# A change to a kernel

A Trainium2 kernel in raw Bass. Each change is traced through the code before it is run; then its result is given, and at the end why.

## The inputs

From the reference program:

~~~python
D_MODEL = 1024
BATCH = 1
SEQ = 256
DEPTH = 1
N_META = 16
EPS = 1e-6
SB_HEADS = 8
SB_HEAD_DIM = D_MODEL // 16
SB_WIDTH = SB_HEADS * SB_HEAD_DIM
SB_BLOCK = 128
GLA_HEADS = 4
GLA_DV = D_MODEL // 8
GLA_DK = GLA_DV // 2
GLA_WIDTH = GLA_HEADS * GLA_DV
GLA_KW = GLA_HEADS * GLA_DK
GLA_GATE_RANK = 16
GLA_TAU = 16.0
GLA_CHUNK = 64
MIX_WIDTH = SB_WIDTH + GLA_WIDTH
IN_SPLITS = [SB_WIDTH, SB_WIDTH, SB_WIDTH, GLA_KW, GLA_KW, GLA_WIDTH, GLA_WIDTH, GLA_GATE_RANK]
IN_COLS = sum(IN_SPLITS)
PEER_HEADS = 8
PEER_NKEYS = 128
PEER_TOPK = 16
PEER_QDIM = 128
PEER_HALF = PEER_QDIM // 2
N_EXPERTS = PEER_NKEYS * PEER_NKEYS
PEER_BLOCK = 256
N_HEADS = 8
HEAD_DIM = 128
ATTN_WIDTH = N_HEADS * HEAD_DIM
N_IDX_HEADS = 8
IDX_DIM = 64
TOPK_MAX = 256
CONV_WIDTH = D_MODEL
CONV_K = 3
D_FF = ((8 * D_MODEL // 3 + 255) // 256) * 256
Q_BLOCK = 128
IDX_SCALE = (N_IDX_HEADS ** -0.5) * (IDX_DIM ** -0.5)
PROJ_WIDTH = int(sum(_PROJ_SIZES))
_drawn_inputs = setup_inputs
def setup_inputs(seed=0):
    out = dict(first_inputs(seed))
    for name, value in second_inputs(seed + 1).items():
        if name != "x":
            out[name + "_2"] = value
    return out
def setup_inputs(seed=0):
    import zlib
    import numpy as np
    out = dict(_drawn_inputs(seed))
    spreads = {}
    factors = {'norm_ffn_g_2': 4.068, 'norm_final_g_2': 2.824}
    for name, (base, spread) in spreads.items():
        noise = np.random.default_rng([zlib.crc32(name.encode()), seed]).standard_normal(out[name].shape)
        drawn = base * np.exp(spread * noise) if base else spread * noise
        out[name] = __import__('jax').numpy.asarray(drawn.astype(out[name].dtype))
    for name, factor in factors.items():
        out[name] = (out[name] * factor).astype(out[name].dtype)
    return out
~~~

## The kernel

This version passes the check below. Parts that the changes do not touch are left out, as marked.

~~~python
import math
from contextlib import ExitStack
import numpy as np
import concourse.bass as bass
from concourse import mybir
F32 = mybir.dt.float32
F32R = mybir.dt.float32r
BF16 = mybir.dt.bfloat16
U32 = mybir.dt.uint32
ALU = mybir.AluOpType
ACT = mybir.ActivationFunctionType
AX = mybir.AxisListType
P = 128
D = 1024
C = D // P
META = 16
REAL = 256
T = META + REAL
EPS = 1e-6
SB_HEADS, SB_DIM = 8, 64
GLA_HEADS, GLA_DK, GLA_DV = 4, 64, 128
GLA_RANK, GLA_TAU = 16, 16.0
SUB = 16
SUBS = REAL // SUB
KEY_BUFS = 4
CLAMP = 40.0
PH, NKEYS, TOPK = 8, 128, 16
CHAINS = 2 * PH
SLOTS = CHAINS * TOPK
ROW = 2 * D
ROWS = 8
DIAGS = 4
SPREAD = TOPK + 8 * (TOPK - 1)
HEADS, HEAD_DIM = 8, 128
IDX_HEADS, IDX_DIM = 8, 64
# ... lines 36 to 38 left out
D_FF = ((8 * D // 3 + 255) // 256) * 256
# ... lines 40 to 42 left out
COLS = 128
# ... lines 44 to 46 left out
def stages():
# ... lines 48 to 51 left out
    first, at = {}, 0
    for name, n in counts:
        first[name] = at
        at += n
    return first, dict(counts), at
# ... lines 57 to 64 stand in the diff
SMALL_COLS = _at
KEYS_COLS = PH * NKEYS
KIWI_COLS = C * (2 * IDX_DIM + IDX_HEADS)
TILE0 = {}
_at = 0
for _name, _n in (("w_in_features", 16), ("w_in_values", 12), ("w_out", 8), ("w_peer_q", 8),
                  ("w_in_2_features", 44), ("w_in_2_values", 12),
                  ("w_in_2_gates", 16), ("w_conv_out_2", 8), ("w_attn_out_2", 8), ("w_out_2", 8), ("w_gate_up_2", 2 * FF)):
# ... lines 73 to 79 stand in the diff
        def sem(name):
            return ctx.enter_context(nc.semaphore(name))
        ps = ctx.enter_context(nc.psum_tensor("ps", [P, 8, 512], F32))
        work = sb("work", [P, NKEYS * REAL])
        ring = sb("ring", [P, RING, BLOCK])
        res = sb("res", [P, C, T])
        w_hi = sb("w_hi", [P, RING, BLOCK], F32R)
        w_lo = sb("w_lo", [P, RING, BLOCK], F32R)
        x_hi = sb("x_hi", [P, C * T], F32R)
        x_lo = sb("x_lo", [P, C * T], F32R)
        small = sb("small", [P, SMALL_COLS])
        ones = sb("ones", [P, P])
        eps = sb("eps", [P, 1])
# ... lines 93 to 98 stand in the diff
            return x[:, 0:C * n].rearrange("p (c t) -> p c t", c=C)
        x_parts = {n: (tokens_of(x_hi, n), tokens_of(x_lo, n)) for n in (T, REAL)}
        def view(name):
# ... lines 102 to 108 stand in the diff
            at, parts = 0, {}
            for name, n in sizes:
                parts[name] = work[:, at:at + n]
                if offsets is not None:
# ... lines 113 to 147 left out
        base = ROWS * ROW
        route = {}
        for name, n in (("qp", PH * REAL), ("sc", CHAINS * 2 * NKEYS), ("v", 2 * TOPK), ("cand", SPREAD),
                        ("tv", SLOTS), ("gate", SLOTS), ("sum", CHAINS), ("rsum", CHAINS), ("ix", 2 * TOPK),
# ... lines 152 to 161 stand in the diff
        expert = route["expert"].bitcast(U32)
        two = carve([("feat2", 60 * T), ("v2", 3 * D), ("kidup", T), ("wi", 16), ("score", 2 * T),
                     ("rel", 2 * T), ("selb", 2 * T), ("top8", 16), ("vis", 144), ("lm", 2 * T), ("pr", 2 * T),
                     ("stat", 4 * 16), ("pT", 2 * W), ("ya", C * REAL), ("yc", C * REAL),
# ... lines 166 to 175 left out
        ya = two["ya"].rearrange("p (c t) -> p c t", c=C)
# ... lines 177 to 182 left out
        outT = ffa["outT"].rearrange("p (c t) -> p c t", c=C)
        sq_late = work[:, NKEYS * REAL - C * T:]
        landed = [sem(f"landed{i}") for i in range(RING)]
        block_begun, w_hi_ready, w_lo_ready = sem("block_begun"), sem("w_hi_ready"), sem("w_lo_ready")
        x_hi_ready, x_lo_ready = sem("x_hi_ready"), sem("x_lo_ready")
        keys_landed, kiwi_landed = sem("keys_landed"), sem("kiwi_landed")
# ... lines 189 to 191 left out
        vec_step, act_step, pool_step = sem("vec_step"), sem("act_step"), sem("pool_step")
        tile_ready = sem("tile_ready")
        tile_taken = [sem(f"tile_taken{i}") for i in range(BANKS)]
        squares_ready, folded, sum_ready, root_ready, normed = (
# ... lines 196 to 199 left out
        kbd_ready, z0_ready, z_ready, z_taken, soft_ready, sp_ready, s_ready, d_ready, a_ready = (
            sem(n) for n in ("kbd_ready", "z0_ready", "z_ready", "z_taken", "soft_ready", "sp_ready",
                             "s_ready", "d_ready", "a_ready"))
        vbd_ready, sb_out_ready, sb_mixed, pe_used_sp = (
            sem(n) for n in ("vbd_ready", "sb_out_ready", "sb_mixed", "pe_used_sp"))
        z0_taken, qbd_zeroed = sem("z0_taken"), sem("qbd_zeroed")
        head_sq, head_sum, head_logged, head_rooted = (
            sem(n) for n in ("head_sq", "head_sum", "head_logged", "head_rooted"))
        q_exp_in, q_exp, q_decayed, k_exp, k_decayed, k_used = (
            sem(n) for n in ("q_exp_in", "q_exp", "q_decayed", "k_exp", "k_decayed", "k_used"))
        gla_masked, gla_meta_taken, gla_out_ready, silu_ready, gla_mixed = (
            sem(n) for n in ("gla_masked", "gla_meta_taken", "gla_out_ready", "silu_ready", "gla_mixed"))
        residual, meta_values_ready = sem("residual"), sem("meta_values_ready")
        key_scores_ready, key_scores_taken, tops_shifted, tops_exp, experts_chosen, gates_ready = (
            sem(n) for n in ("key_scores_ready", "key_scores_taken", "tops_shifted", "tops_exp",
                             "experts_chosen", "gates_ready"))
# ... lines 216 to 223 stand in the diff
            sem(n) for n in ("logits_ready", "masked_ready", "probs_ready", "probs_scaled",
                             "probs_turned", "turned_taken"))
        attn_ready, attn_taken, conv_ready, sigmoid_ready, conv_gated, mixed_ready = (
            sem(n) for n in ("attn_ready", "attn_taken", "conv_ready", "sigmoid_ready", "conv_gated",
                             "mixed_ready"))
        vis_ready = sem("vis_ready")
        X_MIX = 3
        X_CONV, X_ATTN, X_MIXED, X_FFN = X_MIX + 1, X_MIX + 2, X_MIX + 3, X_MIX + 4
        HIDDEN0 = 2 * (X_FFN + 1)
        def split_hi(act, b, turn=None):
# ... lines 234 to 239 left out
            nc.scalar.activation(w_hi[:, k, :], ring[:, k, :], ACT.Copy).then_inc(w_hi_ready, 1)
# ... lines 241 to 247 left out
        def operand_hi(act, n, src, ready, value, each=1, halves=(0, 1)):
            tokens = src.shape[2]
            for half in halves:
                if ready is not None:
                    act.wait_ge(ready, value + each * half)
                c = slice(4 * half, 4 * half + 4)
                nc.scalar.activation(x_parts[tokens][0][:, c, :], src[:, c, :], ACT.Copy).then_inc(x_hi_ready, 1)
        def operand_lo(dve, n, src, halves=(0, 1)):
            tokens = src.shape[2]
            for half in halves:
                dve.wait_ge(x_hi_ready, 2 * n + half + 1)
                c = slice(4 * half, 4 * half + 4)
                nc.vector.tensor_tensor(x_parts[tokens][1][:, c, :], src[:, c, :],
                                        x_parts[tokens][0][:, c, :].bitcast(F32),
                                        ALU.subtract).then_inc(x_lo_ready, 1)
# ... lines 263 to 268 left out
            eng.wait_ge(tile_taken[g % BANKS], g // BANKS + 1)
        def tiles_are_taken(eng, g):
# ... lines 271 to 277 stand in the diff
        @block.sync
        def _(sp):
            for piece in range(4):
                sp.dma_start(res[:, 2 * piece:2 * piece + 2, :].rearrange("p c t -> p (c t)"),
                             x_dram[:, 2 * T * piece:2 * T * (piece + 1)]).then_inc(x_landed[piece], 16)
            sp.dma_start(small[:, :], small_dram).then_inc(small_landed, 16)
# ... lines 284 to 289 stand in the diff
                    sp.dma_start(ring[:, k, :], stream[i * RING + k]).then_inc(landed[k], 16)
            for b in range(BLOCKS // RING * RING, BLOCKS):
# ... lines 292 to 298 stand in the diff
        @block.gpsimd
        def _(pool):
            g = nc.gpsimd
            for tile, value in ((ones[:, :], 1.0), (eps[:, :], EPS), (one["ones_t"], 1.0), (zeros[:, :], 0.0), (ident[:, :], 0.0),
# ... lines 303 to 334 left out
            for n in range(SLOTS):
                if n % TOPK == 0:
                    pool.wait_ge(experts_chosen, n // TOPK + 1)
                if n >= ROWS:
                    pool.wait_ge(row_used, n - ROWS + 1)
                g.indirect_dma_start(
# ... lines 341 to 347 stand in the diff
                            pattern=[[-1, META + P]], channel_multiplier=1).then_inc(vis_ready, 1)
            pool.wait_ge(sigmoid_ready, 1)
            for n in range(C):
                tile_is_taken(pool, TILE0["w_conv_out_2"] + n)
                g.tensor_tensor(yco[:, n, :], yco[:, n, :], feat2[:, GB + n, META:],
                                ALU.mult).then_inc(conv_gated, 1)
# ... lines 354 to 356 left out
        def _(pe):
            mm = nc.tensor.matmul
            def norm(k, tokens):
                pe.wait_ge(folded, k + 1)
                mm(ps[:, norm_bank(k), 0:tokens], ones[:, 0:P], var[:, 0:tokens], start=True,
                   stop=True).then_inc(sum_ready, 1)
            def parts_ready(b, turn=0):
                pe.wait_ge(w_lo_ready, turn * RING + (b + 1))
            def column_block(b, g, tokens, turn=0, tile_turn=None, owed=False, operand=None):
# ... lines 366 to 371 left out
                for n, (c, part) in enumerate(products):
# ... lines 373 to 376 left out
                    last = mm(out, w[:, k, c * P:(c + 1) * P], x[:, c, :], start=n == 0, stop=n == 3 * C - 1)
# ... lines 378 to 380 left out
            def columns(name, tokens, operand, owed=False):
                b0, g0, n = FIRST[name], TILE0[name], COUNT[name]
# ... lines 383 to 521 left out
            for j in range(2):
                last = mm(ps[:, 4 + j, :], ones[:, 0:P], one["sqh"][:, 512 * j:512 * j + 512],
# ... lines 524 to 530 left out
            def turn_tokens(t, bank):
                for c in range(C):
                    last = nc.tensor.transpose(ps[:, bank + c // 4, P * (c % 4):P * (c % 4) + P],
                                               xn2[:, c, P * t:P * t + P], ident[:, :])
                last.then_inc(x_turned, 1)
            def key_scores(h):
# ... lines 537 to 539 left out
                for half in range(2):
                    rows = slice(64 * half, 64 * half + 64)
                    for t in range(2):
                        at = REAL * (h % 2) + P * t
                        last = mm(ps[:, 4 + half, at:at + P], qp[rows, h, t * P:t * P + P],
                                  keys_w[rows, h, :], start=True, stop=True)
                last.then_inc(key_scores_ready, 1)
            pe.wait_ge(normed, 4)
            turn_tokens(0, 6)
            b0, g0 = FIRST["w_peer_q"], TILE0["w_peer_q"]
# ... lines 550 to 553 left out
                else:
                    key_scores(h - 1)
            key_scores(PH - 1)
# ... lines 557 to 582 stand in the diff
            xh4, xl4 = x_hi[:, 0:RING * REAL], x_lo[:, 0:RING * REAL]
            def row_block(b, turn=0, n=0):
                parts_ready(b, turn)
                pe.wait_ge(x_lo_ready, turn * RING + (n + 1))
                k = b % RING
                xh, xl = xh4[:, k * REAL:(k + 1) * REAL], xl4[:, k * REAL:(k + 1) * REAL]
                for n, (w, x) in enumerate([(w_hi, xh), (w_hi, xl), (w_lo, xh)]):
                    for m in range(C):
                        i = mm(ps[:, 4 + m // 2, 256 * (m % 2):256 * (m % 2) + 256], w[:, k, m * P:(m + 1) * P],
                               x, start=False, stop=True, skip_group_check=True)
                        if n == m == 0:
                            i.then_inc(block_begun, 1)
# ... lines 595 to 607 stand in the diff
                for c in range(C):
                    last = mm(ps[:, 5, 8 * t:8 * t + 8], xn[:, c, META + P * t:META + P * t + P],
                              kiwi_w[:, c, P:P + IDX_HEADS], start=c == 0, stop=c == C - 1)
            last.then_inc(kiwi_ready, 1)
            for n in range(16):
# ... lines 613 to 621 left out
                rows = slice(64 * (h % 2), 64 * (h % 2) + 64)
# ... lines 623 to 635 left out
            def attention_turn(n):
# ... lines 637 to 643 left out
                for c in range(t + 1):
                    last = nc.tensor.transpose(turned[:, P * (c + 1):P * (c + 2)],
                                               p[:, META + P * c:META + P * (c + 1)], ident[:, :])
                last.then_inc(probs_turned, 1)
            def attention_values(n):
# ... lines 649 to 653 left out
                cols = slice(P * h, P * h + P)
                mm(o, v2[0:META, 0, cols], pT[0:META, n % 2, 0:P], start=True, stop=False)
                for c in range(t + 1):
                    last = mm(o, v2[:, 1 + c, cols], pT[:, n % 2, P * (c + 1):P * (c + 2)], start=False,
                              stop=c == t)
                last.then_inc(attn_ready, 1)
            b0, g0 = FIRST["w_in_2_gates"], TILE0["w_in_2_gates"]
# ... lines 661 to 675 left out
                    attention_scores(n + 1)
            for n in range(2, 8):
# ... lines 678 to 684 stand in the diff
            with pe.Fori(0, turns) as i:
                for k in range(RING):
                    row_block(b0 + k, i, HIDDEN0 + k)
# ... lines 688 to 694 stand in the diff
            steps = [0]
            def link(ins):
                steps[0] += 1
                ins.then_inc(act_step, 1)
                act.wait_ge(act_step, steps[0])
            def square(src, sq, piece):
                c = slice(2 * piece, 2 * piece + 2)
                a(sq[:, c, :], src[:, c, :], ACT.Square).then_inc(squares_ready, 1)
# ... lines 703 to 709 stand in the diff
                act.wait_ge(tile_ready, turn + g + 1)
                a(out, bank_of(g)[0:rows, 0:tokens], ACT.Copy).then_inc(tile_taken[g % BANKS], 1)
            def ahead(b, turn=None):
                split_hi(act, b + LEAD, turn)
# ... lines 714 to 719 left out
            for piece in range(4):
                act.wait_ge(x_landed[piece], 16)
# ... lines 722 to 819 left out
            def top_exp(c):
                act.wait_ge(tops_shifted, c + 1)
                g = route["gate"][:, TOPK * c:TOPK * c + TOPK]
                a(g, g, ACT.Exp, accum_out=route["sum"][:, c:c + 1]).then_inc(tops_exp, 1)
            def coefficient(n):
                act.wait_ge(dotted, n + 1)
# ... lines 826 to 828 left out
                link(a(route["coef"][:, n:n + 1], route["gelu"][:, n:n + 1], ACT.Copy,
                       scale=route["gate"][:, n:n + 1]))
                if n >= DIAGS:
# ... lines 832 to 844 stand in the diff
            nc.scalar.preload_act_table_set("gelu_and_others")
            for n in range(SLOTS):
                c, s = n // TOPK, n % TOPK
                coefficient(n)
# ... lines 849 to 874 stand in the diff
            a(two["kidup"], ps[:, 4, 0:T], ACT.Copy).then_inc(kiwi_taken, 1)
            a(two["wi"], ps[:, 5, 0:16], ACT.Copy, scale=IDX_SCALE).then_inc(kiwi_taken, 1)
# ... lines 877 to 886 left out
            def probs(n):
# ... lines 888 to 891 left out
                a(pr[:, n % 2, 0:seen], lm[:, n % 2, 0:seen], ACT.Exp, bias=stat[:, 16 + n:17 + n],
                  accum_out=stat[:, 32 + n:33 + n]).then_inc(probs_ready, 1)
# ... lines 894 to 932 left out
            act.wait_ge(tile_ready, TILE0["w_out_2"])
            operand_hi(act, X_MIXED, ya, mixed_ready, 1)
            for n in range(8):
                ahead(FIRST["w_out_2"] + n)
                if n % 2:
# ... lines 938 to 945 stand in the diff
                for k in range(RING):
                    ahead(b0 + k, t)
                    if k < 2:
                        g = g0 + k
# ... lines 950 to 956 left out
            def row_operand(src, b, turn=None):
                ahead(b, turn)
                k = b % RING
                a(x_hi[:, k * REAL:(k + 1) * REAL], src, ACT.Copy).then_inc(x_hi_ready, 1)
            tiles_are_taken(act, g0 + 2 * FF)
            b0 = FIRST["w_down_2"]
            with act.Fori(0, FF // RING) as i:
                for k in range(RING):
                    row_operand(hidden[:, i * RING + k, :], b0 + k, i)
            for n in range(FF // RING * RING, FF):
                row_operand(hidden[:, n, :], b0 + n)
# ... lines 968 to 974 stand in the diff
            steps = [0]
            def link(ins):
                steps[0] += 1
                ins.then_inc(vec_step, 1)
# ... lines 979 to 985 stand in the diff
                if piece == 3:
# ... lines 987 to 993 stand in the diff
                        fold(k, sq, piece)
                for half in range(2):
                    c = slice(4 * half, 4 * half + 4)
                    link(tt(dst[:, c, :], src[:, c, :], small[:, at + 4 * half:at + 4 * half + 4].unsqueeze(2)
                            .broadcast_to([P, 4, n]), ALU.mult))
                dve.wait_ge(root_ready, k + 1)
                for half in range(2):
                    c = slice(4 * half, 4 * half + 4)
                    tt(dst[:, c, :], dst[:, c, :], rstd[:, 0:n].unsqueeze(1).broadcast_to([P, 4, n]),
                       ALU.mult).then_inc(normed, 1)
            def take(g, out, tokens, turn=0, rows=P):
                dve.wait_ge(tile_ready, turn + g + 1)
                v.tensor_copy(out, bank_of(g)[0:rows, 0:tokens]).then_inc(tile_taken[g % BANKS], 1)
            def ahead(b, turn=None):
                split_lo(dve, b + LEAD, turn)
# ... lines 1009 to 1130 left out
            def add_tiles(name, norm_id, sq):
                for n in range(8):
                    ahead(FIRST[name] + n)
                    g = TILE0[name] + n
                    dve.wait_ge(tile_ready, g + 1)
                    tt(res[:, n, META:], res[:, n, META:], bank_of(g)[:, 0:REAL], ALU.add).then_inc(
                        tile_taken[g % BANKS], 1)
                    if n % 2 == 0 and n:
                        fold(norm_id, sq, n // 2 - 1)
                fold(norm_id, sq, 3)
# ... lines 1141 to 1151 left out
            def settled():
                dve.wait_ge(vec_step, steps[0])
            def mark(ins):
                steps[0] += 1
                ins.then_inc(vec_step, 1)
# ... lines 1157 to 1225 left out
            def dot(n):
# ... lines 1227 to 1230 left out
                if n >= 2:
                    dve.wait_ge(dotted, n - 1)
                bank = (6, 0)[t]
                v.tensor_tensor_reduce(
                    R["product"][:, D * (n % 2):D * (n % 2) + D], gathered[:, n % ROWS, 0:D],
                    ps[:, bank:bank + 2, :].rearrange("p b n -> p (b n)"), 1.0, 0.0, ALU.mult, ALU.add,
                    R["dot"][:, n:n + 1]).then_inc(dotted, 1)
# ... lines 1238 to 1241 left out
                        route_step(0, step)
            for step in range(STEPS):
                route_step(1, step)
# ... lines 1245 to 1259 stand in the diff
                if c + 2 < CHAINS:
                    for step in ((0, 1), (2, 3))[s] if s < 2 else (s + 2,):
# ... lines 1262 to 1285 stand in the diff
            for t in range(2):
                seen = META + P * (t + 1)
                for h in range(IDX_HEADS):
# ... lines 1289 to 1293 left out
                    ts(out, ps[:, 4 + n % 2, 0:seen], 0.0, two["wi"][:, n:n + 1], ALU.max,
                       ALU.mult).then_inc(idx_taken, 1)
# ... lines 1296 to 1315 left out
            at = SMALL["conv"][0]
# ... lines 1317 to 1361 left out
            for n in range(8):
# ... lines 1363 to 1367 left out
                dve.wait_ge(tile_taken[g % BANKS], g // BANKS + 1)
                dve.wait_ge(conv_gated, n + 1)
                i = tt(ya[:, n, :], yc[:, n, :], yco[:, n, :], ALU.add)
# ... lines 1371 to 1378 stand in the diff
                for k in range(RING):
                    ahead(b0 + k, i)
                    if k > 1:
                        g = g0 + k
                        dve.wait_ge(tile_taken[(g - 2) % BANKS], i + ((g - 2) // BANKS + 1))
                        dve.wait_ge(tile_ready, i * RING + (g + 1))
                        tt(hidden[:, i * 2 + (k - 2), :], bank_of(g)[:, 0:REAL], sg[:, k - 2, :],
                           ALU.mult).then_inc(tile_taken[g % BANKS], 1)
            def row_operand(src, n, b, turn=None):
                k, t = b % RING, 0 if turn is None else turn
                dve.wait_ge(x_hi_ready, t * RING + (n + 1))
                part = slice(k * REAL, (k + 1) * REAL)
                tt(x_lo[:, part], src, x_hi[:, part].bitcast(F32), ALU.subtract).then_inc(x_lo_ready, 1)
                ahead(b, turn)
            b0 = FIRST["w_down_2"]
            with dve.Fori(0, FF // RING) as i:
                for k in range(RING):
# ... lines 1396 to 1404 stand in the diff
def rows_to_blocks(w):
    return w.reshape(-1, P, BLOCK)
def kernel(**inputs):
# ... lines 1408 to 1410 left out
    w1, w2 = a["w_in"][0], a["w_in_2"][0]
    o1 = np.cumsum([0, 512, 512, 512, 256, 256, 512, 512, 16])
    o2 = np.cumsum([0, 1024, 1024, 1024, 512, 64, 8, 1024, 1024, 1024, 1024, 1024])
    def cut(w, o, *ids):
        return np.concatenate([w[:, o[i]:o[i + 1]] for i in ids], axis=1)
    gate = a["w_gate_2"][0].reshape(D, FF // 2, 1, 2 * COLS)
    up = a["w_up_2"][0].reshape(D, FF // 2, 1, 2 * COLS)
    gate_up = np.concatenate([gate, up], axis=2).reshape(D, 2 * D_FF)
    stream = np.concatenate([
# ... lines 1420 to 1432 left out
    assert stream.shape == (BLOCKS, P, BLOCK)
    def features(w):
        return w.reshape(C, P, -1).transpose(1, 0, 2).reshape(P, -1)
# ... lines 1436 to 1445 stand in the diff
        "conv": a["conv_w_2"][0].reshape(CONV_K * C, P).T,
    }
    small = np.concatenate([parts[k].reshape(P, n) for k, (_, n) in SMALL.items()], axis=1)
    tokens = np.concatenate([a["meta_tokens"], a["x"][0]])
# ... lines 1450 to 1461 stand in the diff
~~~

## The check

Each version is built for the chip and then run in the instruction-level simulator with its race detector on. The run must end, and the outputs must be finite and agree with the reference within bounds. A version can fail by a data race, a semaphore race, a deadlock, NaN or inf, wrong values, a read of memory that it has not written, or a refusal by the build. The simulator fills memory that was never written with NaN and refuses most reads of bytes that still belong to an earlier tile.

## Change 1, to the kernel above

~~~diff
--- before.py
+++ after.py
@@ -57,8 +57,8 @@
 FIRST, COUNT, BLOCKS = stages()
 SMALL = {}
 _at = 0
-for _name, _n in (("glr", C * GLA_RANK), ("meta_2", C * META), ("gate_up", GLA_HEADS * GLA_DK), ("norm1", C), ("norm2", C),
-                  ("norm_f", C), ("norm_mix", C), ("norm_ffn", C), ("norm_final", C), ("sb_norm", 4),
+for _name, _n in (("glr", C * GLA_RANK), ("gate_up", GLA_HEADS * GLA_DK), ("norm1", C), ("norm2", C),
+                  ("norm_ffn", C), ("norm_final", C), ("sb_norm", 4),
                   ("gla_norm", 4), ("b_gate", 2), ("conv", CONV_K * C)):
     SMALL[_name] = (_at, _n)
     _at += _n
@@ -73,7 +73,7 @@
     TILE0[_name] = _at
     _at += _n
 BANKS = 4
-def build(nc, stream, rows_dram, small_dram, keys_dram, kiwi_dram, x_dram, out_dram):
+def build(nc, stream, rows_dram, small_dram, keys_dram, kiwi_dram, x_dram, gain_rows_dram, meta_2_dram, out_dram):
     with ExitStack() as ctx:
         def sb(name, shape, dt=F32):
             return ctx.enter_context(nc.sbuf_tensor(name, shape, dt))
@@ -93,6 +93,9 @@
         zeros = sb("zeros", [P, P])
         ident = sb("ident", [P, P])
         iota = sb("iota", [P, NKEYS])
+        gain_rows = sb("gain_rows", [P, 2 * D])
+        gain_f, gain_mix = gain_rows[:, 0:D], gain_rows[:, D:2 * D]
+        meta_tok = sb("meta_tok", [META, D])
         spare = sb("spare", [P, 2 * T])
         var, rstd = spare[:, 0:T], spare[:, T:2 * T]
         def tokens_of(x, n):
@@ -102,7 +105,6 @@
             at, n = SMALL[name]
             return small[:, at:at + n]
         glr_w = view("glr").rearrange("p (c n) -> p c n", c=C)
-        meta_2 = view("meta_2").rearrange("p (c t) -> p c t", c=C)
         gate_up_w = view("gate_up")
         one_at = {}
         def carve(sizes, offsets=None):
@@ -152,10 +154,10 @@
                         ("pos", TOPK), ("hi", TOPK), ("lo", TOPK), ("af", TOPK), ("bf", TOPK), ("row1", TOPK),
                         ("eq1", TOPK * TOPK), ("eq2", TOPK * TOPK), ("i1", TOPK), ("i2", TOPK),
                         ("expert", SLOTS), ("dot", SLOTS), ("gelu", SLOTS), ("coef", SLOTS),
-                        ("diag", DIAGS * P), ("product", 2 * D), ("ytok", D)):
+                        ("diag", DIAGS * P), ("product", 2 * D), ("scaled", D), ("normed", D), ("stats", 24)):
             route[name] = work[:, base:base + n]
             base += n
-        assert base <= one_at["keys"], base
+        assert base <= one_at["sq"], base
         qp = route["qp"].rearrange("p (h t) -> p h t", h=PH)
         sc = route["sc"].rearrange("p (c n) -> p c n", c=CHAINS)
         diag = route["diag"].rearrange("p (d n) -> p d n", d=DIAGS)
@@ -216,8 +218,11 @@
         row_landed = [sem(f"row_landed{i}") for i in range(ROWS)]
         row_used, dotted, diag_ready, x_turned = (
             sem(n) for n in ("row_used", "dotted", "diag_ready", "x_turned"))
-        y_summed, y_taken, y_turned, y_ready = (
-            sem(n) for n in ("y_summed", "y_taken", "y_turned", "y_ready"))
+        gains_landed = sem("gains_landed")
+        tok_scaled, tok_rooted, tok_kept, tok_normed, tok_turned, kept_turned = (
+            sem(n) for n in ("tok_scaled", "tok_rooted", "tok_kept", "tok_normed", "tok_turned", "kept_turned"))
+        early_hi, early_lo, xn_copied = sem("early_hi"), sem("early_lo"), sem("xn_copied")
+        y_ready = sem("y_ready")
         kiwi_ready, kiwi_taken, idx_ready, idx_taken = (
             sem(n) for n in ("kiwi_ready", "kiwi_taken", "idx_ready", "idx_taken"))
         logits_ready, masked_ready, probs_ready, probs_scaled, probs_turned, turned_taken = (
@@ -271,7 +276,7 @@
             for bank in range(BANKS):
                 eng.wait_ge(tile_taken[bank], (g - bank + BANKS - 1) // BANKS)
         def norm_bank(k):
-            return 2 if k in (2, 5) else 7
+            return 2 if k == 3 else 7
         def bank_of(g):
             return ps[:, g % BANKS, :]
         block = ctx.enter_context(nc.Block())
@@ -284,6 +289,8 @@
             for b in range(RING):
                 sp.dma_start(ring[:, b, :], stream[b]).then_inc(landed[b], 16)
             sp.dma_start(one["keys"], keys_dram).then_inc(keys_landed, 16)
+            sp.dma_start(gain_rows[:, :], gain_rows_dram).then_inc(gains_landed, 16)
+            sp.dma_start(meta_tok[:, :], meta_2_dram).then_inc(gains_landed, 16)
             with sp.Fori(1, BLOCKS // RING) as i:
                 for k in range(RING):
                     sp.wait_ge(w_lo_ready, i * RING + (k + 1 - RING))
@@ -292,7 +299,7 @@
                 sp.wait_ge(w_lo_ready, b + 1 - RING)
                 sp.dma_start(ring[:, b % RING, :], stream[b]).then_inc(landed[b % RING], 16)
             for half in range(2):
-                sp.wait_ge(normed, 2 * 5 + half + 1)
+                sp.wait_ge(normed, 2 * 3 + half + 1)
                 part = slice(half * 4 * REAL, (half + 1) * 4 * REAL)
                 sp.dma_start(out_dram[:, part], outT.rearrange("p c t -> p (c t)")[:, part]).then_inc(stored, 16)
             sp.wait_ge(stored, 32)
@@ -341,7 +348,7 @@
                     out=gathered[:, n % ROWS, :], out_offset=None, in_=rows_dram,
                     in_offset=bass.IndirectOffsetOnAxis(ap=expert[:, n:n + 1], axis=0)
                 ).then_inc(row_landed[n % ROWS], 16)
-            pool.wait_ge(y_ready, 1)
+            pool.wait_ge(dotted, SLOTS)
             g.memset(two["vis"], 0.0).then_inc(pool_step, 1)
             pool.wait_ge(pool_step, 4)
             g.affine_select(out=two["vis"], in_=two["vis"], compare_op=ALU.is_ge, fill=NEG, base=META,
@@ -557,26 +564,52 @@
             tiles_are_taken(pe, g0 + PH)
             turn_tokens(1, 0)
             X_BANK, Y_BANK = (6, 0), (4, 2)
+            def open_rows(t):
+                for c in range(C):
+                    mm(ps[:, Y_BANK[t] + c // 4, P * (c % 4):P * (c % 4) + P],
+                       res[:, c, META + P * t:META + P * t + P], ident[:, :], start=c % 4 == 0, stop=False,
+                       skip_group_check=True)
             def add_row(n):
                 t, k = n // (SLOTS // 2), n % (SLOTS // 2)
                 pe.wait_ge(diag_ready, n + 1)
                 for j in range(2):
                     last = mm(ps[:, Y_BANK[t] + j, :], diag[:, n % DIAGS, :],
                               gathered[:, n % ROWS, D + 512 * j:D + 512 * j + 512],
-                              start=k == 0, stop=k == SLOTS // 2 - 1)
+                              start=False, stop=k == SLOTS // 2 - 1, skip_group_check=True)
                 last.then_inc(row_used, 1)
-            def turn_sums(t, done):
-                pe.wait_ge(y_taken, 2 * t + 2)
+            def turn_normed(half, at):
+                pe.wait_ge(tok_normed, at)
+                for c in range(4 * half, 4 * half + 4):
+                    last = nc.tensor.transpose(ps[:, 6 + half, P * (c % 4):P * (c % 4) + P],
+                                               route["normed"][:, P * c:P * c + P], ident[:, :])
+                last.then_inc(tok_turned, 1)
+            def turn_meta():
+                pe.wait_ge(tok_normed, 3)
+                pe.wait_ge(xn_copied, 2)
+                pe.wait_ge(early_lo, 2)
                 for c in range(C):
-                    last = nc.tensor.transpose(ps[:, X_BANK[t] + c // 4, P * (c % 4):P * (c % 4) + P],
-                                               route["ytok"][:, P * c:P * c + P], ident[:, :])
-                last.then_inc(done, 1)
+                    last = nc.tensor.transpose(ps[:, 6, META * c:META * c + META],
+                                               route["normed"][0:META, P * c:P * c + P], ident[0:META, 0:META])
+                last.then_inc(tok_turned, 1)
+            def turn_kept(t):
+                pe.wait_ge(tok_kept, t + 1)
+                for c in range(C):
+                    last = nc.tensor.transpose(ps[:, 4 + c // 4, P * (c % 4):P * (c % 4) + P],
+                                               route["scaled"][:, P * c:P * c + P], ident[:, :])
+                last.then_inc(kept_turned, 1)
             pe.wait_ge(key_scores_taken, PH)
+            open_rows(0)
             for n in range(SLOTS):
+                if n == SLOTS // 2:
+                    open_rows(1)
                 add_row(n)
-                if n == SLOTS // 2 + 4:
-                    turn_sums(0, y_turned)
-            turn_sums(1, y_ready)
+                if n == SLOTS // 2 + 18:
+                    turn_normed(0, 1)
+                    turn_normed(1, 2)
+                elif n == SLOTS // 2 + 20:
+                    turn_kept(0)
+                elif n == SLOTS // 2 + 26:
+                    turn_meta()
             def open_sums():
                 for n in range(4):
                     mm(ps[:, 4 + n, :], zeros[:, :], res[:, 0:2, 0:REAL], start=True, stop=True)
@@ -595,13 +628,19 @@
             def close_sums():
                 mm(ps[:, 7, 0:1], zeros[:, :], ones[:, 0:1], start=False, stop=True,
                    skip_group_check=True).then_inc(y_ready, 1)
-            norm(2, REAL)
-            norm(3, T)
+            pe.wait_ge(early_hi, 3)
+            pe.wait_ge(early_lo, 3)
+            for half in range(2):
+                turn_normed(half, 4 + half)
             b0, g0 = FIRST["w_in_2_features"], TILE0["w_in_2_features"]
             for n in range(4):
                 column_block(b0 + n, g0 + n, T, operand=X_MIX if n == 0 else None)
+                if n == 0:
+                    turn_kept(1)
             xn = tokens_of(sq_late, T)
             pe.wait_ge(kiwi_landed, 16)
+            pe.wait_ge(xn_copied, 5)
+            pe.wait_ge(residual, 4)
             for c in range(C):
                 mm(ps[:, 4, 0:T], kiwi_w[:, c, 0:P], xn[:, c, :], start=c == 0, stop=c == C - 1)
             for t in range(2):
@@ -678,7 +717,7 @@
                 column_block(FIRST["w_conv_out_2"] + n, TILE0["w_conv_out_2"] + n, REAL)
             columns("w_attn_out_2", REAL, X_ATTN)
             columns("w_out_2", REAL, X_MIXED)
-            norm(4, REAL)
+            norm(2, REAL)
             columns("w_gate_up_2", REAL, X_FFN)
             open_sums()
             b0, turns = FIRST["w_down_2"], FF // RING
@@ -688,7 +727,7 @@
             for k in range(turns * RING, FF):
                 row_block(b0 + k, 0, HIDDEN0 + k)
             close_sums()
-            norm(5, REAL)
+            norm(3, REAL)
         @block.scalar
         def _(act):
             a = nc.scalar.activation
@@ -703,7 +742,7 @@
             def root(k):
                 nc.scalar.preload_act_table_set("natural_log_exp_and_others")
                 act.wait_ge(sum_ready, k + 1)
-                n = T if k in (0, 3) else REAL
+                n = T if k == 0 else REAL
                 link(a(rstd[:, 0:n], ps[:, norm_bank(k), 0:n], ACT.Ln, scale=1.0 / D, bias=eps[:, 0:1]))
                 a(rstd[:, 0:n], rstd[:, 0:n], ACT.Exp, scale=-0.5).then_inc(root_ready, 1)
             def take(g, out, tokens, turn=0, rows=P):
@@ -832,13 +871,44 @@
                     act.wait_ge(row_used, n - DIAGS + 1)
                 a(diag[:, n % DIAGS, :], ident[:, :], ACT.Copy,
                   scale=route["coef"][:, n:n + 1]).then_inc(diag_ready, 1)
-            def take_sums(t):
-                act.wait_ge(row_used, SLOTS // 2 * (t + 1))
-                if t:
-                    act.wait_ge(y_turned, 1)
-                for j in range(2):
-                    a(route["ytok"][:, 512 * j:512 * j + 512], ps[:, (4, 2)[t] + j, :],
-                      ACT.Copy).then_inc(y_taken, 1)
+            stats = route["stats"].rearrange("p (t k) -> p t k", t=3)
+            def token_squares(t, k):
+                src = ps[:, (4, 2)[t]:(4, 2)[t] + 2, :] if k == 0 else route["scaled"].rearrange(
+                    "p (b n) -> p b n", b=2)
+                if k == 0:
+                    act.wait_ge(row_used, SLOTS // 2 * (t + 1))
+                else:
+                    act.wait_ge(tok_scaled, t + 1)
+                link(a(route["normed"].rearrange("p (b n) -> p b n", b=2), src, ACT.Square, scale=D ** -0.5,
+                       accum_out=stats[:, t, k:k + 1]))
+            def first_root(t):
+                link(a(stats[:, t, 2:3], stats[:, t, 0:1], ACT.Ln, bias=eps[:, 0:1]))
+                link(a(stats[:, t, 3:4], stats[:, t, 2:3], ACT.Exp, scale=-1.0))
+                link(a(stats[:, t, 4:5], stats[:, t, 2:3], ACT.Copy, scale=-0.5))
+            def second_root(t):
+                link(a(stats[:, t, 5:6], stats[:, t, 1:2], ACT.Ln, scale=stats[:, t, 3:4], bias=eps[:, 0:1]))
+                a(stats[:, t, 6:7], stats[:, t, 5:6], ACT.Exp, scale=-0.5,
+                  bias=stats[:, t, 4:5]).then_inc(tok_rooted, 1)
+                a(stats[:, t, 7:8], stats[:, t, 2:3], ACT.Exp, scale=-0.5).then_inc(tok_rooted, 1)
+            def meta_root():
+                act.wait_ge(gains_landed, 32)
+                link(a(route["normed"][0:META, :], meta_tok[:, :], ACT.Square, scale=D ** -0.5,
+                       accum_out=stats[0:META, 2, 0:1]))
+                link(a(stats[0:META, 2, 2:3], stats[0:META, 2, 0:1], ACT.Ln, bias=eps[0:META, 0:1]))
+                a(stats[0:META, 2, 6:7], stats[0:META, 2, 2:3], ACT.Exp, scale=-0.5).then_inc(tok_rooted, 1)
+            xn_late = tokens_of(sq_late, T)
+            def turned_part(half, tokens):
+                n = tokens.stop - tokens.start
+                if n == META:
+                    return ps[:, 6, 0:C * META].rearrange("p (c t) -> p c t", c=C), slice(0, C)
+                return ps[:, 6 + half, :].rearrange("p (c t) -> p c t", c=4), slice(4 * half, 4 * half + 4)
+            def part_hi(at, half, tokens, signal):
+                src, c = turned_part(half, tokens)
+                act.wait_ge(tok_turned, at)
+                a(x_parts[T][0][:, c, tokens], src, ACT.Copy).then_inc(signal, 1)
+            def part_copy(half, tokens):
+                src, c = turned_part(half, tokens)
+                a(xn_late[:, c, tokens], src, ACT.Copy).then_inc(xn_copied, 1)
             act.wait_ge(consts, CONSTS)
             for c in range(2):
                 top_exp(c)
@@ -849,26 +919,42 @@
                 if s == 12 and c + 2 < CHAINS:
                     nc.scalar.preload_act_table_set("natural_log_exp_and_others")
                     top_exp(c + 2)
+                    if n == SLOTS // 2 + 12:
+                        meta_root()
+                        first_root(0)
+                        second_root(0)
                     nc.scalar.preload_act_table_set("gelu_and_others")
                 if n == SLOTS // 2 + 3:
-                    take_sums(0)
-            take_sums(1)
+                    token_squares(0, 0)
+                elif n == SLOTS // 2 + 5:
+                    token_squares(0, 1)
+                elif n == SLOTS // 2 + 20:
+                    for half in range(2):
+                        part_hi(1 + half, half, slice(META, META + P), early_hi)
+                elif n == SLOTS // 2 + 22:
+                    for half in range(2):
+                        part_copy(half, slice(META, META + P))
+                elif n == SLOTS // 2 + 28:
+                    part_hi(3, 0, slice(0, META), early_hi)
+                    part_copy(0, slice(0, META))
+            nc.scalar.preload_act_table_set("natural_log_exp_and_others")
+            token_squares(1, 0)
+            first_root(1)
+            token_squares(1, 1)
+            second_root(1)
+            act.dma_start(two["ya"][:, 0:KIWI_COLS], kiwi_dram).then_inc(kiwi_landed, 16)
+            for half in range(2):
+                part_hi(4 + half, half, slice(META + P, T), x_hi_ready)
+            b0, g0 = FIRST["w_in_2_features"], TILE0["w_in_2_features"]
+            ahead(b0)
+            for half in range(2):
+                part_copy(half, slice(META + P, T))
+            ahead(b0 + 1)
             sq = tokens_of(sq_late, T)
             sq_r = tokens_of(sq_late, REAL)
-            act.wait_ge(y_ready, 1)
-            act.dma_start(two["ya"][:, 0:KIWI_COLS], kiwi_dram).then_inc(kiwi_landed, 16)
-            for piece in range(4):
-                act.wait_ge(residual, piece + 1)
-                square(res[:, :, META:], sq_r, piece)
-            root(2)
-            for piece in range(4):
-                act.wait_ge(normed, 2 * 2 + piece // 2 + 1)
-                square(res, sq, piece)
-            root(3)
-            operand_hi(act, X_MIX, sq, normed, 2 * 3 + 1)
-            b0, g0 = FIRST["w_in_2_features"], TILE0["w_in_2_features"]
             for n in range(4):
-                ahead(b0 + n)
+                if n > 1:
+                    ahead(b0 + n)
                 take(g0 + n, feat2[:, n, :], T)
             ahead(b0 + 4)
             act.wait_ge(kiwi_ready, 1)
@@ -938,8 +1024,8 @@
                     tile_is_taken(act, TILE0["w_out_2"] + n - 1)
                     tile_is_taken(act, TILE0["w_out_2"] + n)
                     square(res[:, :, META:], sq_r, n // 2)
-            root(4)
-            operand_hi(act, X_FFN, tokens_of(sq_late, REAL), normed, 2 * 4 + 1)
+            root(2)
+            operand_hi(act, X_FFN, tokens_of(sq_late, REAL), normed, 2 * 2 + 1)
             b0, g0 = FIRST["w_gate_up_2"], TILE0["w_gate_up_2"]
             def gate_tiles(turn=None):
                 t = 0 if turn is None else turn
@@ -968,7 +1054,7 @@
             for piece in range(4):
                 act.wait_ge(residual, 4 + piece + 1)
                 square(res[:, :, META:], sq_r, piece)
-            root(5)
+            root(3)
         @block.vector
         def _(dve):
             v = nc.vector
@@ -979,7 +1065,7 @@
                 dve.wait_ge(vec_step, steps[0])
             tt, ts, stt = v.tensor_tensor, v.tensor_scalar, v.scalar_tensor_tensor
             def fold(k, sq, piece):
-                n = T if k in (0, 3) else REAL
+                n = T if k == 0 else REAL
                 dve.wait_ge(squares_ready, 4 * k + piece + 1)
                 if piece:
                     link(tt(sq[:, 0:2, :], sq[:, 0:2, :], sq[:, 2 * piece:2 * piece + 2, :], ALU.add))
@@ -987,7 +1073,7 @@
                     tt(var[:, 0:n], sq[:, 0, :], sq[:, 1, :], ALU.add).then_inc(folded, 1)
                     dve.wait_ge(folded, k + 1)
             def norm(k, src, gain, dst, sq=None):
-                n = T if k in (0, 3) else REAL
+                n = T if k == 0 else REAL
                 at = SMALL[gain][0]
                 for piece in range(4):
                     if sq is not None:
@@ -1245,15 +1331,40 @@
             for c in range(2):
                 gates(c, 0)
                 gates(c, 1)
-            def add_turned(t, bank, signal):
-                for m in range(4):
-                    r = res[:, 2 * m:2 * m + 2, META + P * t:META + P * t + P]
-                    i = tt(r, r, ps[:, bank + m // 2, 256 * (m % 2):256 * (m % 2) + 256].rearrange(
-                        "p (c t) -> p c t", c=2), ALU.add)
-                    if signal is None:
-                        mark(i)
-                    else:
-                        i.then_inc(signal, 1)
+            stats = route["stats"].rearrange("p (t k) -> p t k", t=3)
+            xn_late = tokens_of(sq_late, T)
+            def scale_sums(t):
+                dve.wait_ge(row_used, SLOTS // 2 * (t + 1))
+                dve.wait_ge(gains_landed, 32)
+                tt(R["scaled"], ps[:, (4, 2)[t]:(4, 2)[t] + 2, :].rearrange("p b n -> p (b n)"), gain_f,
+                   ALU.mult).then_inc(tok_scaled, 1)
+            def norm_tokens(t):
+                dve.wait_ge(tok_rooted, (2, 4)[t])
+                for half in range(2):
+                    cols = slice(512 * half, 512 * half + 512)
+                    stt(R["normed"][:, cols], R["scaled"][:, cols], stats[:, t, 6:7], gain_mix[:, cols], ALU.mult,
+                        ALU.mult).then_inc(tok_normed, 1)
+            def keep_tokens(t):
+                dve.wait_ge(tok_rooted, (3, 5)[t])
+                dve.wait_ge(tok_normed, (2, 5)[t])
+                ts(R["scaled"], R["scaled"], stats[:, t, 7:8], None, ALU.mult).then_inc(tok_kept, 1)
+            def norm_meta():
+                dve.wait_ge(tok_rooted, 1)
+                dve.wait_ge(tok_turned, 2)
+                stt(R["normed"][0:META, :], meta_tok[:, :], stats[0:META, 2, 6:7], gain_mix[0:META, :], ALU.mult,
+                    ALU.mult).then_inc(tok_normed, 1)
+            def part_lo(half, tokens, ready, at, signal):
+                if tokens.stop == META:
+                    src, c = ps[:, 6, 0:C * META].rearrange("p (c t) -> p c t", c=C), slice(0, C)
+                else:
+                    src, c = ps[:, 6 + half, :].rearrange("p (c t) -> p c t", c=4), slice(4 * half, 4 * half + 4)
+                dve.wait_ge(ready, at)
+                tt(x_parts[T][1][:, c, tokens], src, x_parts[T][0][:, c, tokens].bitcast(F32),
+                   ALU.subtract).then_inc(signal, 1)
+            def take_kept(t, half):
+                dve.wait_ge(kept_turned, t + 1)
+                v.tensor_copy(res[:, 4 * half:4 * half + 4, META + P * t:META + P * t + P],
+                              ps[:, 4 + half, :].rearrange("p (c t) -> p c t", c=4)).then_inc(residual, 1)
             for n in range(SLOTS):
                 c, s = n // TOPK, n % TOPK
                 dot(n)
@@ -1262,24 +1373,41 @@
                         route_step(c + 2, step)
                 if c and c + 1 < CHAINS and s in (2, 3):
                     gates(c + 1, s - 2)
-                if n == SLOTS // 2 + 8:
-                    dve.wait_ge(y_turned, 1)
-                    add_turned(0, 6, None)
+                k = n - SLOTS // 2
+                if k == 3:
+                    scale_sums(0)
+                elif k == 16:
+                    norm_tokens(0)
+                elif k == 18:
+                    keep_tokens(0)
+                elif k == 21:
+                    part_lo(0, slice(META, META + P), early_hi, 1, early_lo)
+                elif k == 22:
+                    part_lo(1, slice(META, META + P), early_hi, 2, early_lo)
+                elif k == 24:
+                    norm_meta()
+                elif k == 26:
+                    take_kept(0, 0)
+                elif k == 27:
+                    take_kept(0, 1)
+                elif k == 30:
+                    part_lo(0, slice(0, META), early_hi, 3, early_lo)
             def add_sums(n):
                 dve.wait_ge(y_ready, n)
                 for m in range(4):
                     r = res[:, 2 * m:2 * m + 2, META:]
                     tt(r, r, ps[:, 4 + m, :].rearrange("p (c t) -> p c t", c=2), ALU.add).then_inc(residual, 1)
-            dve.wait_ge(y_ready, 1)
-            settled()
-            add_turned(1, 0, residual)
-            link(v.tensor_copy(res[:, :, 0:META], meta_2))
-            dve.wait_ge(residual, 4)
-            norm(2, res[:, :, META:], "norm_f", res[:, :, META:], tokens_of(sq_late, REAL))
-            norm(3, res, "norm_mix", tokens_of(sq_late, T), tokens_of(sq_late, T))
-            operand_lo(dve, X_MIX, tokens_of(sq_late, T))
+            scale_sums(1)
+            norm_tokens(1)
             b0, g0 = FIRST["w_in_2_features"], TILE0["w_in_2_features"]
-            for n in range(5):
+            for half in range(2):
+                part_lo(half, slice(META + P, T), x_hi_ready, 2 * X_MIX + half + 1, x_lo_ready)
+            ahead(b0)
+            keep_tokens(1)
+            ahead(b0 + 1)
+            for half in range(2):
+                take_kept(1, half)
+            for n in range(2, 5):
                 ahead(b0 + n)
             dve.wait_ge(kiwi_taken, 2)
             dve.wait_ge(vis_ready, 1)
@@ -1371,8 +1499,8 @@
                 if n % 4 == 3:
                     i.then_inc(mixed_ready, 1)
             operand_lo(dve, X_MIXED, ya)
-            add_tiles("w_out_2", 4, tokens_of(sq_late, REAL))
-            norm(4, res[:, :, META:], "norm_ffn", tokens_of(sq_late, REAL))
+            add_tiles("w_out_2", 2, tokens_of(sq_late, REAL))
+            norm(2, res[:, :, META:], "norm_ffn", tokens_of(sq_late, REAL))
             operand_lo(dve, X_FFN, tokens_of(sq_late, REAL))
             b0, g0 = FIRST["w_gate_up_2"], TILE0["w_gate_up_2"]
             with dve.Fori(0, FF // 2) as i:
@@ -1396,9 +1524,9 @@
                     row_operand(hidden[:, i * RING + k, :], HIDDEN0 + k, b0 + k, i)
             for n in range(FF // RING * RING, FF):
                 row_operand(hidden[:, n, :], HIDDEN0 + n, b0 + n)
-            add_sums(2)
+            add_sums(1)
             dve.wait_ge(residual, 8)
-            norm(5, res[:, :, META:], "norm_final", outT, tokens_of(sq_late, REAL))
+            norm(3, res[:, :, META:], "norm_final", outT, tokens_of(sq_late, REAL))
 def columns_to_blocks(w):
     n = w.shape[1]
     return w.reshape(C, P, n // COLS, COLS).transpose(2, 1, 0, 3).reshape(n // COLS, P, BLOCK)
@@ -1436,10 +1564,9 @@
     ki, wi = cut(w2, o2, 4), cut(w2, o2, 5)
     keys = np.concatenate([a["sub_keys1"][0].transpose(2, 0, 1), a["sub_keys2"][0].transpose(2, 0, 1)])
     parts = {
-        "glr": features(cut(w1, o1, 7)), "meta_2": features(a["meta_tokens_2"].T),
+        "glr": features(cut(w1, o1, 7)),
         "gate_up": np.concatenate([a["w_gate_up"][0]] * (P // GLA_RANK)),
         "norm1": features(a["norm1_g"][0]), "norm2": features(a["norm2_g"][0]),
-        "norm_f": features(a["norm_f_g"]), "norm_mix": features(a["norm_mix_g_2"][0]),
         "norm_ffn": features(a["norm_ffn_g_2"][0]), "norm_final": features(a["norm_final_g_2"]),
         "sb_norm": a["sb_norm_g"][0].reshape(4, P).T, "gla_norm": a["gla_norm_g"][0].reshape(4, P).T,
         "b_gate": a["b_gate_up"][0].reshape(2, P).T,
@@ -1450,12 +1577,15 @@
     arrays = {"stream": stream, "rows": np.concatenate([a["expert_u"][0], a["expert_v"][0]], axis=1), "small": np.ascontiguousarray(small),
               "keys": np.ascontiguousarray(keys.reshape(P, -1)),
               "kiwi": np.ascontiguousarray(features(np.concatenate([ki, ki, wi], axis=1))),
+              "gain_rows": np.ascontiguousarray(np.broadcast_to(
+                  np.concatenate([a["norm_f_g"], a["norm_mix_g_2"][0]]), (P, 2 * D))),
+              "meta_2": a["meta_tokens_2"],
               "tokens": np.ascontiguousarray(features(tokens.T))}
     nc = bacc.Bacc("TRN2", target_bir_lowering=False, num_devices=1,
                    dynamic_dma_scratch_size=2048)
     dram = {k: nc.dram_tensor(f"in_{k}", v.shape, F32, kind="ExternalInput").ap() for k, v in arrays.items()}
     out = nc.dram_tensor("out_dram", (P, C * REAL), F32, kind="ExternalOutput").ap()
-    build(nc, dram["stream"], dram["rows"], dram["small"], dram["keys"], dram["kiwi"], dram["tokens"], out)
+    build(nc, dram["stream"], dram["rows"], dram["small"], dram["keys"], dram["kiwi"], dram["tokens"], dram["gain_rows"], dram["meta_2"], out)
     r = run_bass_kernel_spmd(nc, [{f"in_{k}": v for k, v in arrays.items()}], core_ids=[0])
     got = r.results[0]["out_dram"]
     return np.ascontiguousarray(got.reshape(P, C, REAL).transpose(2, 1, 0)).reshape(1, REAL, D)
~~~

### Trace

1. Hunks in order.
- Header: `small` loses `meta_2`, `norm_f` and `norm_mix`. New SBUF: `gain_rows` [P, 2048] and `meta_tok` [16, 1024].
- `route`: `ytok` becomes `scaled`, `normed` and `stats`, and the assert now names `one_at["sq"]`.
- Semaphores: `y_summed`, `y_taken`, `y_turned` go; ten are added. `norm_bank` and the norm numbers drop from 0..5 to 0..3.
- sync: two DMAs on `gains_landed`. pool: waits `dotted` instead of `y_ready`.
- PE: `open_rows`, `turn_normed`, `turn_meta`, `turn_kept` on banks 2 to 7.
- ACT and DVE: per-token norms, operand parts in x_hi/x_lo, `xn_late`, `res` refilled. Host: two new inputs.

2. Space. In bytes per partition: work 131072; ring, w_hi and w_lo 49152 with RING 4 (two gates plus two ups per trip); res 8704; x_hi and x_lo 17408; small 450 columns, 1800; ones, zeros, ident and iota 2048; eps 4; gain_rows 8192; meta_tok 4096; spare 2176. The sum is 224652. 224 KiB less the 2048 of `dynamic_dma_scratch_size=2048` is 227328, leaving 2676. RING and any further allocation stand on lines left out, so this is close but fits on what is printed.

3. Route extent. 16384 rows, qp to 18432, sc to 22528, ..., eq1 from 23368, expert from 23912, diag to 25448, product to 27496, scaled to 28520, normed to 29544, stats to 29568. `sq_late` starts at 32768 - 2176 = 30592, so `xn_late` does not meet `stats`. The offset `one_at["sq"]` is left out. Could `normed` lie over `keys`? Its first write is `token_squares(0, 0)` behind `row_used` 128. PE finishes matmuls in program order, and `key_scores` precedes those rows. Closed.

4. Accumulation. `open_rows(0)` starts at c = 0 and c = 4, one per bank; c = 1..3 use start=False. The Trainium skill (PSUM) says a first_mm clears the bits of the whole 2 KiB bank, so c = 1..3 overwrite, and later `add_row` calls with start=False add to all 512 columns. out = res.T, tokens by features, which matches gathered rows. Banks 4 and 5 are free by `pe.wait_ge(key_scores_taken, PH)`; banks 2 and 3 by `tiles_are_taken(pe, g0 + PH)`.

5. Mathematics. stats0 = mean(x²) through scale D^-0.5. L1 = Ln(stats0 + eps), stats3 = exp(-L1), stats4 = -L1/2. L2 = Ln(stats1·stats3 + eps), stats6 = exp(-L2/2 - L1/2). So `scaled`·stats6·gain_mix is norm_mix of norm_f, and stats7 = exp(-L1/2) gives the kept residual. Meta tokens use only the second norm. The meta columns of `res` are no longer refilled; the later printed uses start at column META, but for `open_sums`, which multiplies `res[:, 0:2, 0:REAL]` by `zeros`.

6. `tok_rooted`: at n = 140 (c = 8, s = 12, c + 2 = 10) meta gives 1 and token block 0 gives 2, 3; the tail gives 4, 5. DVE waits 2, 3, 1, 4, 5 as needed. `tok_normed`: 1, 2, meta 3, then 4, 5; PE waits the same. `tok_turned`: 1, 2, 3, 4, 5 against `part_hi`. `xn_copied`: 2 + 1 + 2 = 5. `residual`: four `take_kept`. `early_hi` and `early_lo`: 3 each. All agree. `gains_landed` is waited at 32, the full total of both DMAs.

7. Deadlock in the loop. DVE at n = 131 waits `row_used` 128, needing only dots up to 127. ACT squares after coefficients 131 and 133. DVE n = 144 norms after ACT's 140. PE turns after row 146; ACT n = 148 waits for it, and its coefficient 148 needs dot 148, which DVE reaches since its n = 146 `keep_tokens(0)` waits only earlier events. DVE n = 149 waits `early_hi` 1 from ACT 148. PE row 154 waits meta (DVE 152), copies (ACT 150) and lows (DVE 150). ACT 156 and DVE 158 follow. No cycle.

8. WAR on `normed` and `scaled`. ACT's square writes end before `tok_rooted`, as each passes `link`. `norm_meta` overwrites rows 0:16 only after `tok_turned` 2. The final `token_squares(1, 0)` overwrites after `row_used` 256, and PE read the meta rows at 154. `keep_tokens` writes in place after `tok_rooted` 3 or 5 and `tok_normed` 2 or 5; `scale_sums(1)` follows `row_used` 256, behind `turn_kept(0)`. Closed.

9. Does `turn_normed(0, 4)` overwrite bank 6 while ACT still copies the meta part? PE waits `early_hi` 3 but not `xn_copied` 3. It also waits `tok_normed` 4, which needs `tok_rooted` 4, an ACT instruction after that copy. The Trainium skill (TensorE) calls ACT strict FIFO, so the increment follows the copy.

10. Reads together. ACT `token_squares(0, 0)` and DVE `scale_sums(0)` both read banks 4 and 5 after `row_used` 128, with nothing between them; likewise banks 2 and 3 at the end, and bank 6 in `part_copy` against `part_lo`. The Trainium skill (PSUM) states that read-against-read by these two engines on one bank and quadrant collides on silicon. No byte is altered, so whether the simulator's detector reports it cannot be settled from the code. This stays an open risk for a PSUM bank conflict.

11. Banks 4 and 5 under `turn_kept`. For t = 0, `tok_kept` 1 follows both readers. For t = 1, `tok_kept` 2 follows `take_kept(0, 1)` on DVE. The kiwi matmul in bank 4 waits `residual` 4. Column tiles: TILE0 is 44, bank 0; X in banks 0 and 1 was last read by dot 255, Y in 2 and 3 before `tok_normed` 4. All precede.

12. Tail weight pipeline. ACT does `ahead(b0)`, two copies, `ahead(b0 + 1)`, then takes. PE block b0 needs x_lo_ready 7, 8, made by DVE before its `ahead(b0)`. `turn_kept(1)` needs `keep_tokens(1)`, which follows DVE `ahead(b0)` and needs no take by ACT. Block b0 + 1 uses bank 1, free. `split_hi`'s waits are partly left out; a wait on block b0 or b0 + 1 beginning is satisfiable. No cycle on the printed lines.

13. Overlays. `vis` lies at 21328..21472 inside `sc`; its readers are DVE route steps, ended before dot 255, and pool waits `dotted` 256. The kiwi DMA into `ya` follows `row_used` 256, after expert, dot and gelu were consumed. `y_ready` now gets one increment and `add_sums(1)` waits 1.

14. Renumbering: `normed` 5, 6 for X_FFN, 7, 8 for the store; `norm_bank(3)` is 2, away from the sums in 4 to 7. Shapes: meta transpose [16, 128] with `ident[0:META, 0:META]` gives [128, 16], eight of which fill 128 columns of bank 6. Legal.

15. Weighing. No ordering fault on bytes and no wrong count was found. The riskiest new write is the reuse of bank 6, closed by `pe.wait_ge(tok_normed, at)` through `tok_rooted` 4. The remaining doubts are the simultaneous ACT and DVE reads of one bank, then the thin SBUF margin. The forecast is a pass.

Verdict before the run: it passes the check (chance of passing: 73 in 100).

### Result

The version failed with a data race.

~~~text
PsumBankConflict: PSUM bank conflict (core 0): Activation READ(ps) and the earlier DVE READ(ps) both use PSUM bank 4, partitions 0-31, and nothing orders them: the earlier instruction is DVE instruction #776 and engine Activation is only synchronized with DVE instructions through #772.
Prior Instruction I-10318 : DVE TensorTensor wait:S[gains_landed]>=32 out=[dt.float32@work_set+27496:[[32768, 128], [1, 1024]]] in=[dt.float32@ps_set+2048:[[4096, 128], [1, 1024]], dt.float32@gain_rows_set:[[2048, 128], [1, 1024]]] op=AluOpType.mult  update:S[tok_scaled]++1
Current Instruction I-7349 : ACT Activation wait:S[row_used]>=128 out=[dt.float32@work_set+28520:[[32768, 128], [1, 1024]], dt.float32@work_set+29544:[[32768, 128], [1, 1]]] in=[dt.float32@ps_set+2048:[[4096, 128], [1, 1024]], 0, 0.03125, 0] func=ActivationFunctionType.Square  update:S[act_step]++1
~~~

## Trying a fix

Step 10 of the trace found this. DVE #776 (I-10318, `scale_sums(0)`) and Activation I-7349, the Square of `token_squares(0, 0)`, both read bank 4 behind `row_used` 128. Its other pairs, `scale_sums(1)` with `token_squares(1, 0)` and `part_lo` with `part_copy`, need an order too.

~~~diff
--- before.py
+++ after.py
@@ -878,6 +878,5 @@
                 if k == 0:
                     act.wait_ge(row_used, SLOTS // 2 * (t + 1))
-                else:
-                    act.wait_ge(tok_scaled, t + 1)
+                act.wait_ge(tok_scaled, t + 1)
                 link(a(route["normed"].rearrange("p (b n) -> p b n", b=2), src, ACT.Square, scale=D ** -0.5,
                        accum_out=stats[:, t, k:k + 1]))
@@ -907,6 +906,7 @@
                 act.wait_ge(tok_turned, at)
                 a(x_parts[T][0][:, c, tokens], src, ACT.Copy).then_inc(signal, 1)
-            def part_copy(half, tokens):
+            def part_copy(half, tokens, ready, at):
                 src, c = turned_part(half, tokens)
+                act.wait_ge(ready, at)
                 a(xn_late[:, c, tokens], src, ACT.Copy).then_inc(xn_copied, 1)
             act.wait_ge(consts, CONSTS)
@@ -934,8 +934,9 @@
                 elif n == SLOTS // 2 + 22:
                     for half in range(2):
-                        part_copy(half, slice(META, META + P))
+                        part_copy(half, slice(META, META + P), early_lo, half + 1)
                 elif n == SLOTS // 2 + 28:
                     part_hi(3, 0, slice(0, META), early_hi)
-                    part_copy(0, slice(0, META))
+                elif n == SLOTS // 2 + 30:
+                    part_copy(0, slice(0, META), early_lo, 3)
             nc.scalar.preload_act_table_set("natural_log_exp_and_others")
             token_squares(1, 0)
@@ -949,5 +950,5 @@
             ahead(b0)
             for half in range(2):
-                part_copy(half, slice(META + P, T))
+                part_copy(half, slice(META + P, T), x_lo_ready, 2 * X_MIX + half + 1)
             ahead(b0 + 1)
             sq = tokens_of(sq_late, T)
~~~

ACT now reads each shared bank after DVE's read. The new waits could deadlock, but `tok_scaled` 1 follows dot 131, `early_lo` 2 follows dot 150 and `early_lo` 3 follows dot 158, each already needed by ACT's coefficient of that number. The meta copy moves from 156 to 158 for this. In the tail `x_lo_ready` 7 and 8 need only `part_hi`. Space and counts stay. A fault hidden behind this first stop is the main remaining risk. Chance of passing: 82 in 100.

The patched version passed the check.

The run confirms that the patched waits leave no conflict for the check, though the version was not run on a chip. It cures the fault by ordering the two engines' reads, and gives up their overlap. No run tested the `part_copy` hunks or the move of the meta copy alone. The forecast's "ACT now reads each shared bank after DVE's read" fails for `part_hi`, which reads banks 6 and 7 before `part_lo`.

## Why change 1 failed

The deciding rule is the one on the PSUM page that step 10 cites: two engines may not access one bank and quadrant at once, reads against reads included. Before the change only ACT's `take_sums` read the row sums. DVE read their transposes in other banks through `add_turned`, so the two never shared a bank here.

A chip would be harmed if the reads overlap. That page reports `PSUM_COLLISION` on 20 of 20 executes for this pairing, mostly with wrong data.

The trace in hindsight. Step 10 found the pair, then said "No byte is altered" and that the detector's behaviour "cannot be settled". The page it cited says that colliding reads mostly return wrong data, and the run reported the conflict as a data race.

Step 15 weighed this missing order as a doubt and forecast a pass.

Step 10's list of other pairs was incomplete. Banks 2 and 3 at the tail are right, but bank 7 was missed: at n = 150 DVE's `part_lo(1, ...)` follows dot 150, the last dot that ACT has waited for before `part_copy`. Bank 6 is open in the meta part too, where `part_copy` directly follows `part_hi` and `part_lo` waits that same `early_hi`. The patched version orders all of these.

To carry over. When a change lets ScalarE and VectorE both access one bank and quadrant of PSUM, look for a chain of waits, direct or through other engines, that orders one access after the other. A shared wait on the producing matmul orders neither reader after the other, and two reads of one bank and quadrant that nothing orders are a conflict.
